# A change to a kernel

A Trainium2 kernel in Tile for eight cores. Each change is traced through the code before it is run; then its result is given, and at the end why.

## The inputs

From the reference program:

~~~python
D_MODEL = 1024
BATCH = 1
SEQ = 512
DEPTH = 1
N_MEM = 256
A_HEADS = 8
A_HEAD_DIM = 64
A_WIDTH = A_HEADS * A_HEAD_DIM
IDX_HEADS = 8
IDX_DIM = 64
TOPK_MAX = 256
Q_BLOCK = 128
CONV_WIDTH = 512
CONV_K = 3
X_HEADS = 4
X_HEAD_DIM = D_MODEL // X_HEADS
D_FF = 2816
ROPE_THETA = 10000.0
EPS = 1e-6
SPLITS = (A_WIDTH, A_HEAD_DIM, A_HEAD_DIM, IDX_HEADS * IDX_DIM, IDX_DIM, IDX_HEADS,
          CONV_WIDTH, CONV_WIDTH, CONV_WIDTH, D_MODEL, D_MODEL)
IN_WIDTH = (A_WIDTH + 2 * A_HEAD_DIM + IDX_HEADS * IDX_DIM + IDX_DIM + IDX_HEADS
            + 3 * CONV_WIDTH + 2 * D_MODEL)
kernel_name = "hybrid_dsa_shortconv_gated_block"
_drawn_inputs = setup_float32
def setup_float32(seed: int = 0) -> dict:
    key = jax.random.key(0)
    ks = iter(jax.random.split(key, 32))
    def w(shape, fan_in):
        return jax.random.normal(next(ks), (DEPTH,) + shape, jnp.float32) * fan_in ** -0.5
    def gain(n):
        return 1.0 + 0.05 * jax.random.normal(next(ks), (DEPTH, n), jnp.float32)
    x = jax.random.normal(next(ks), (BATCH, SEQ, D_MODEL), jnp.float32)
    mem = jax.random.normal(next(ks), (BATCH, N_MEM, D_MODEL), jnp.float32)
    return {
        "x": x,
        "mem": mem,
        "ffn1_pre_g": gain(D_MODEL),
        "ffn1_post_g": gain(D_MODEL),
        "ffn1_w1": w((D_MODEL, D_FF), D_MODEL),
        "ffn1_w3": w((D_MODEL, D_FF), D_MODEL),
        "ffn1_w2": w((D_FF, D_MODEL), D_FF),
        "mix_pre_g": gain(D_MODEL),
        "mix_post_g": gain(D_MODEL),
        "w_in": w((D_MODEL, IN_WIDTH), D_MODEL),
        "conv_w": w((CONV_K, CONV_WIDTH), CONV_K),
        "w_a_out": w((A_WIDTH, D_MODEL), A_WIDTH),
        "w_b_out": w((CONV_WIDTH, D_MODEL), CONV_WIDTH),
        "w_out": w((D_MODEL, D_MODEL), D_MODEL),
        "mem_g": gain(D_MODEL),
        "xattn_pre_g": gain(D_MODEL),
        "xattn_post_g": gain(D_MODEL),
        "xattn_w_q": w((D_MODEL, D_MODEL), D_MODEL),
        "xattn_w_kv": w((D_MODEL, 2 * D_MODEL), D_MODEL),
        "xattn_w_o": w((D_MODEL, D_MODEL), D_MODEL),
        "ffn2_pre_g": gain(D_MODEL),
        "ffn2_post_g": gain(D_MODEL),
        "ffn2_w1": w((D_MODEL, D_FF), D_MODEL),
        "ffn2_w3": w((D_MODEL, D_FF), D_MODEL),
        "ffn2_w2": w((D_FF, D_MODEL), D_FF),
    }
def setup_float32(seed=0):
    import zlib
    import numpy as np
    out = dict(_drawn_inputs(seed))
    spreads = {}
    factors = {'ffn2_pre_g': 3.087, 'ffn2_post_g': 4.123}
    for name, (base, spread) in spreads.items():
        noise = np.random.default_rng([zlib.crc32(name.encode()), seed]).standard_normal(out[name].shape)
        drawn = base * np.exp(spread * noise) if base else spread * noise
        out[name] = __import__('jax').numpy.asarray(drawn.astype(out[name].dtype))
    for name, factor in factors.items():
        out[name] = (out[name] * factor).astype(out[name].dtype)
    return out
def setup_inputs():
    return {k: jnp.asarray(v).astype(jnp.bfloat16) for k, v in setup_float32(0).items()}
~~~

## The kernel

This version passes the check below. Parts that the changes do not touch are left out, as marked.

~~~python
import numpy as np
import ml_dtypes
from concourse import mybir
import concourse.bass as bass
BF = mybir.dt.bfloat16
F32 = mybir.dt.float32
A = mybir.AluOpType
ACTF = mybir.ActivationFunctionType
AX = mybir.AxisListType
P = 128
T = 512
D = 1024
TOK = 64
NDT = 8
# ... lines 15 to 28 left out
def _tables():
    p = np.arange(P)
    ident = np.eye(P, dtype=np.float32)
    dup = (p[:, None] % 64 == p[None, :] % 64).astype(np.float32)
    swap = (p[:, None] == (p[None, :] ^ 32)).astype(np.float32)
    ones = np.ones((P, P), np.float32)
# ... lines 35 to 38 left out
    for r in range(8):
        pos = r * TOK + np.arange(TOK)
# ... lines 41 to 49 left out
def kernel(tc, ins, outs):
    nc = tc.nc
    V, S, G, PE = nc.vector, nc.scalar, nc.gpsimd, nc.tensor
# ... lines 53 to 56 left out
    groups = [list(range(8))]
    pid = nc.sync.partition_id()
    with tc.sbuf_pool(name="keep", bufs=1) as kp, tc.sbuf_pool(name="work", bufs=2) as wp, tc.psum_pool(name="ps", bufs=7) as pp, tc.psum_pool(name="pw", bufs=1) as pwp, tc.manual_schedule():
        def ps(name):
            t = pp.tile([P, 512], F32, tag="ps", name=name)
            return t
        def load(out, in_):
            nc.sync.dma_start(out=out, in_=in_)
        def pieces(w, src, rows, cols, gates=()):
# ... lines 66 to 74 left out
        def warm(n):
            for _ in range(n):
                PE.matmul(wps[:], lhsT=ident, rhs=cb[:], start=True, stop=True)
        def v3(ap):
            return ap.rearrange("p (k t) -> p k t", t=TOK)
        def fl(t):
            return t[:].rearrange("p k t -> p (k t)")
        def bt(r, n=8):
            return r[:].unsqueeze(1).to_broadcast([P, n, TOK])
        def bg(g, n=8):
            return g.unsqueeze(2).to_broadcast([P, n, TOK])
        def small(nm, n=1, dt=F32):
            return wp.tile([P, n], dt, tag=nm, name=nm)
        B0 = kp.tile([P, 4096], BF, name="B0")
        B1 = kp.tile([P, 4096], BF, name="B1")
        B2 = kp.tile([P, 4096], BF, name="B2")
        def halves(b):
            return [b[:, i * 2048:(i + 1) * 2048].rearrange("p (r f) -> p r f", r=8) for i in range(2)]
        def quarters(b):
            return [b[:, i * 1024:(i + 1) * 1024].rearrange("p (r f) -> p r f", r=8) for i in range(4)]
        u1_r, u2_r = halves(B0), halves(B1)
# ... lines 96 to 101 stand in the diff
        load(xo[:], ins["x"][0])
        cb = kp.tile([P, 512], BF, name="cb")
        load(cb[:], cb_d[:, :])
        ident, dup, swap, ones = (cb[:, i * P:(i + 1) * P] for i in range(4))
        gv1 = kp.tile([8, P], BF, name="gv1")
        load(gv1[:], ins["ffn1_pre_g"][0, :].rearrange("(o p) -> o p", p=P))
        gv = kp.tile([76, P], BF, name="gv")
        def ffn_w13(n):
            w1 = kp.tile([P, NDT, FF], BF, tag="w1", name=n + "w1")
            w3 = kp.tile([P, NDT, FF], BF, tag="w3", name=n + "w3")
            s1 = ins[n + "_w1"][0].rearrange("(o p) f -> p o f", p=P)
            s3 = ins[n + "_w3"][0].rearrange("(o p) f -> p o f", p=P)
            for k in range(0, NDT, 2):
# ... lines 115 to 117 left out
        def ffn_w2(n):
            w2 = kp.tile([P, 3, D], BF, tag="w2", name=n + "w2")
            s2 = ins[n + "_w2"][0]
            pieces(w2, s2[0:256, :].rearrange("(o p) f -> p o f", p=P), 2, D)
            for j in range(2):
                load(w2[0:96, 2, j * 512:(j + 1) * 512], s2[256:352, j * 512:(j + 1) * 512])
            return w2
        f1w13 = ffn_w13("ffn1")
        eps_t = kp.tile([P, 2], F32, name="eps_t")
        V.memset(eps_t[:, 0:1], EPS)
        V.memset(eps_t[:, 1:2], 4 * EPS)
        dm = kp.tile([P, 2], F32, name="dm")
# ... lines 130 to 136 stand in the diff
                inc = cc.remote_dma_broadcast_einops(dst, src, remote_sem=s, repeat="R p f -> S p R f")
                cc.wait_inc(s, inc, acquire=[dst])
            def alltoall(dst, src):
# ... lines 140 to 173 stand in the diff
                return w
            memt = [kp.tile([P, D], BF, tag=f"mem{i}", name=f"mem{i}") for i in range(2)]
            for i in range(2):
                for j in range(2):
                    load(memt[i][:, j * 512:(j + 1) * 512], ins["mem"][0, i * P:(i + 1) * P, j * 512:(j + 1) * 512])
            f1w2 = ffn_w2("ffn1")
# ... lines 180 to 182 left out
            w_qa = wload("w_in", 0, 512)
            mask_t = kp.tile([P, T], BF, name="mask_t")
            load(mask_t[:], mask_d[bass.ds(pid, 1), :, :].rearrange("o p f -> (o p) f"))
            w_cv = kp.tile([P, 8, 1024], BF, tag="w_in_1736", name="w_in_1736")
# ... lines 187 to 192 stand in the diff
                order = [(k, m, wi) for k in range(4) for m in range(3) for wi in range(2)]
                order2 = [(k, m, wi) for m in range(3) for wi in range(2) for k in range(4, 8)]
                hid = []
                def mm(k, m, wi):
                    if k == 0:
                        acc[m, wi] = ps(f"{nm}a{m}{wi}")
                    PE.matmul(acc[m, wi][0:msz[m], :], lhsT=(w1, w3)[wi][:, k, m * P:m * P + msz[m]], rhs=rhs(k), start=(k == 0), stop=(k == NDT - 1))
                for o in order:
                    mm(*o)
                if mid:
                    mid()
                for k, m, wi in order2:
# ... lines 205 to 227 stand in the diff
                    self.nm, self.scale, self.eps, self.hb, self.Sx, self.g2 = nm, scale, eps, hb, Sx, g2
                    self.g1 = gcol(g1)
                    self.parts = []
                    self.tt = kp.tile([P, 8, TOK], BF, tag="tt", bufs=1, name=nm + "tt")
                    if g2:
                        self.tg = kp.tile([P, 8, TOK], BF, tag="tg_", bufs=1, name=nm + "tg")
# ... lines 234 to 267 stand in the diff
                    V.tensor_tensor(a[:], a[:], r[:], A.mult)
                    hss = kp.tile([P, TOK], F32, tag="hss", bufs=2, name=nm + "hss")
# ... lines 270 to 280 stand in the diff
                    nm = self.nm
                    m = kp.tile([P, 8, TOK], F32, tag="fs0", name=nm + "m")
                    G.tensor_tensor(m[:], self.tt[:], bt(r), A.mult)
                    h = kp.tile([P, 8, TOK], F32, tag="h", bufs=2, name=nm + "h")
                    G.tensor_tensor(h[:], m[:], hf[:], A.add)
                    return h
            def next_in(h, gname, nm):
                hb = kp.tile([P, 8, TOK], BF, tag="hb", bufs=2, name=nm + "hb")
                G.tensor_copy(hb[:], h[:])
                xg = kp.tile([P, 8, TOK], BF, tag="xg", bufs=2, name=nm + "xg")
                G.tensor_tensor(xg[:], h[:], bg(gcol(gname)), A.mult)
                return hb, xg
            xs = {}
            def own_x():
# ... lines 295 to 310 stand in the diff
                    mj = wp.tile([P, D], BF, tag="w2k", bufs=4, name="mj")
                    S.activation(mj[:], memt[i][:], ACTF.Square, accum_out=mss[:, i:i + 1])
            hid = ffn_a(lambda k: u1_r[k // 4][:, :, (k % 4) * TOK:(k % 4 + 1) * TOK], f1w13, "f1", mem_stats)
            own_x()
            S.activation(mss[:, 2:4], mss[:, 0:2], ACTF.Sqrt, bias=eps_t[:, 0:1], scale=1.0 / D)
            V.reciprocal(mss[:, 2:4], mss[:, 2:4])
            mdg = kp.tile([P, 2, P], BF, name="mdg")
            for i in range(2):
                V.tensor_scalar(mdg[:, i, :], ident, mss[:, 2 + i:3 + i], None, A.mult)
            KO, IO, VO = 0, 640, 64
            wk5t = kp.tile([P, 5, NDT, 128], BF, tag="wk5", name="wk5t")
            wk5 = [wk5t[:, i] for i in range(5)]
            wk_ops = []
            for j, (off, sw) in enumerate(((KO, 0), (IO, 0), (KO, 1), (IO, 1), (VO, 0))):
                for d in range(2):
                    if sw:
                        wk_ops.append((wk5[j][:, :, d * 64:d * 64 + 32], w_kq[:, :, off + 32:off + 64]))
                        wk_ops.append((wk5[j][:, :, d * 64 + 32:d * 64 + 64], w_kq[:, :, off:off + 32]))
                    else:
                        wk_ops.append((wk5[j][:, :, d * 64:d * 64 + 64], w_kq[:, :, off:off + 64]))
            def wk_run(n):
                for _ in range(n):
# ... lines 333 to 338 left out
            def mem_evac():
                for k2, pt in mts:
                    S.copy(mT[:, k2 * 2:k2 * 2 + 2, :].rearrange("p k f -> p (k f)"), pt[:])
                mts.clear()
            def mem_transpose(k2):
                pt = ps("mpt")
                for k in range(2):
# ... lines 346 to 386 stand in the diff
            mem_transpose(3)
            mem_evac()
            def proj(pt, c0, w, col, m, x):
                for k in range(NDT):
                    PE.matmul(pt[0:m, c0:c0 + TOK], lhsT=w[:, k, col:col + m], rhs=x[:, k, :], start=(k == 0), stop=(k == NDT - 1))
            kp5 = ps("kp5")
            for j in range(5):
                proj(kp5, j * TOK, wk5[j], 0, P, hg)
# ... lines 395 to 399 left out
            ka = wp.tile([P, 2, TOK], F32, tag="ka", bufs=1, name="ka")
            kb = wp.tile([P, 2, TOK], F32, tag="kb", bufs=1, name="kb")
            k5 = kp5[:, 0:320].rearrange("p (j t) -> p j t", t=TOK)
            V.tensor_tensor(ka[:], k5[:, 0:2, :], bt(cr, 2), A.mult)
            V.tensor_tensor(kb[:], k5[:, 2:4, :], bt(sr, 2), A.mult)
            V.tensor_tensor(kvx[:, 0:2, :], ka[:], kb[:], A.add)
            V.tensor_tensor(kvx[:, 2, :], k5[:, 4, :], r2[:], A.mult)
            allgather(kvx_r[:], fl(kvx))
# ... lines 408 to 470 left out
            V.scalar_tensor_tensor(sh[:], sc[:], bmax[:], mask_t[:], A.mult, A.add)
            PE.matmul(qsp[:, 256:512], lhsT=swap, rhs=qraw[:, 4:8, :].rearrange("p k t -> p (k t)"), start=True, stop=True)
            cvp = ps("cvp")
            for i in range(8):
                q_proj(cvp, i * TOK, w_cv, i * P, u)
            run(64)
            cv = kp.tile([P, 8, TOK], F32, tag="mem0", name="cv")
            cj = kp.tile([P, T], BF, tag="mA", name="cj")
            cja = kp.tile([P, T], BF, tag="mg", name="cja")
# ... lines 480 to 487 left out
            th2 = small("th2", 2)
            V.tensor_scalar(th2[:], off[:], w / 5, lo0, A.mult, A.add)
            lo = small("lo")
            V.memset(lo[:], lo0)
# ... lines 492 to 498 stand in the diff
                allgather(halo_r[:], halo_s[:].rearrange("p a b -> p (a b)"))
                hs = wp.tile([P, 8, 8], F32, tag="hsel", bufs=1, name="hsel")
                G.tensor_tensor(hs[:], halo_r[:].rearrange("p r f -> p f r"), core_t[:, 128:136].unsqueeze(1).to_broadcast([P, 8, 8]), A.mult)
                G.tensor_tensor(hs[:, :, 0:4], hs[:, :, 0:4], hs[:, :, 4:8], A.add)
                G.tensor_tensor(hs[:, :, 0:2], hs[:, :, 0:2], hs[:, :, 2:4], A.add)
# ... lines 504 to 510 stand in the diff
                G.tensor_tensor(zt[:], cext[:, :, 1:TOK + 1], cw(1), A.mult)
                G.tensor_tensor(z[:], z[:], zt[:], A.add)
                G.tensor_tensor(zt[:], cext[:, :, 2:TOK + 2], cw(2), A.mult)
                G.tensor_tensor(z[:], z[:], zt[:], A.add)
# ... lines 515 to 519 left out
            def ev1():
                cvb = kp.tile([P, 4, TOK], F32, tag="mkv_s", name="cvb")
                S.copy(cvb[:], v3(st["cbp"][:, 0:256]))
                yb = kp.tile([P, 4, TOK], BF, tag="yb", name="yb")
                G.tensor_tensor(yb[:], st["z"][:], cvb[:], A.mult)
# ... lines 525 to 531 left out
            tg = [kp.tile([P, 8, TOK], BF, name=f"tg{i}") for i in range(2)]
# ... lines 533 to 563 left out
            S.activation(cja[:], sh[:], ACTF.Sign, bias=hi[:], scale=-1.0, accum_out=cu[:])
            run(1000)
            w_bo = wload("w_b_out", 0, D, rows=4, tag="wk5")
            w_ao = wload("w_a_out", 0, D, rows=4, tag="w_in_512")
            w_o = wload("w_out", 0, D, tag="w_in_1736")
            w_xq = wload("xattn_w_q", 0, D, tag="w_in_2760")
            w_xo = wload("xattn_w_o", 0, D, tag="w_in_3784")
            f2w13 = ffn_w13("ffn2")
            f2w2 = ffn_w2("ffn2")
            gate(1)
            zz = wp.tile([P, T], F32, tag="w2k", bufs=4, name="zz")
# ... lines 575 to 578 left out
            thr = small("thr")
            V.tensor_scalar(oh[:], io8[:], cu[:], None, A.is_equal)
            j8 = small("j8", 8)
            V.tensor_tensor_reduce(j8[:], oh[:], m8[:], 1.0, 0.0, A.mult, A.add, thr[:])
# ... lines 583 to 589 stand in the diff
                for e in range(2):
                    PE.matmul(vp[e * 64:e * 64 + 64, t * P:(t + 1) * P], lhsT=kvx_r[:, 2 * t + e, 128:192], rhs=ident, start=True, stop=True)
            vN = kp.tile([P, 4, P], BF, name="vN")
            S.copy(vN[:], vp[:].rearrange("p (a b) -> p a b", b=P))
            lps = []
            for j, (b, t0) in enumerate(JS):
                lp = ps("lp")
                PE.matmul(lp[:], lhsT=qT[b:b + 64, 4 + t0:6 + t0, :], rhs=kvx_r[b:b + 64, :, 0:64], start=True, stop=True)
                lps.append(lp)
            mkp = ps("mkp")
            for k in range(NDT):
                PE.matmul(mkp[:, 0:256], lhsT=wkv[:, 0, k, :], rhs=mT[:, k, :], start=(k == 0), stop=(k == NDT - 1))
            for mt in range(2):
                for k in range(NDT):
                    PE.matmul(mkp[:, 256 + mt * P:256 + (mt + 1) * P], lhsT=mT[:, k, mt * P:(mt + 1) * P], rhs=wkv[:, 1, k, :], start=(k == 0), stop=(k == NDT - 1))
            ybp = ps("ybp")
            for t in range(8):
                for k in range(4):
                    PE.matmul(ybp[:, t * TOK:(t + 1) * TOK], lhsT=w_bo[:, k, t * P:(t + 1) * P], rhs=st["yb"][:, k, :], start=(k == 0), stop=(k == 3))
            mB = kp.tile([P, 8, TOK], BF, tag="hid1", name="mB")
# ... lines 610 to 612 left out
                ml = wp.tile([P, T], F32, tag="w2k", bufs=4, name="ml")
# ... lines 614 to 620 left out
            def norm_t(j):
                V.reciprocal(sms[j][:], sms[j][:])
                dg = wp.tile([P, P], BF, tag="dg", name="dg")
                V.tensor_scalar(dg[:], ident, sms[j][:], None, A.mult)
                tp = ps("tp")
                for t in range(4):
                    PE.matmul(tp[:, t * P:(t + 1) * P], lhsT=pes[j][:, t * P:(t + 1) * P], rhs=dg[:], start=True, stop=True)
                return tp
            op_ = ps("op")
            def evac_t(j, tp):
                dst = pTp[:, :, j * P:(j + 1) * P]
                if j % 2 == 0:
                    V.tensor_copy(dst, tp[:].rearrange("p (a b) -> p a b", b=P))
                else:
                    S.copy(dst, tp[:].rearrange("p (a b) -> p a b", b=P))
            def pv(j):
                for t in range(4):
                    PE.matmul(op_[:, j * P:(j + 1) * P], lhsT=vN[:, t, :], rhs=pTp[:, t, j * P:(j + 1) * P], start=(t == 0), stop=(t == 3))
            soft(0)
            soft(1)
# ... lines 641 to 650 stand in the diff
            evac_t(3, t3_)
            warm(2)
            pv(0)
            pv(1)
            pv(2)
            warm(1)
            pv(3)
            oT = kp.tile([P, 4, TOK], BF, tag="oT", name="oT")
            V.tensor_copy(oT[0:64], v3(op_[0:64, 0:256]))
            S.copy(oT[64:128], v3(op_[64:128, 256:512]))
            warm(2)
            V.scalar_tensor_tensor(fl(mB), fl(tg[1]), 1.0, ybp[:], A.add, A.mult)
            mkv_s = kp.tile([P, 512], BF, name="mkv_s")
            S.copy(mkv_s[:], mkp[:])
            allgather(mkv_r, mkv_s[:])
            preload(ACTF.Sqrt, sms[3][0:1, 0:1])
            mA = kp.tile([P, 8, TOK], BF, tag="mA", name="mA")
            mg = kp.tile([P, 8, TOK], BF, tag="mg", name="mg")
            for i in range(2):
                yap = ps("yap")
                for t in range(4):
                    for k in range(4):
                        PE.matmul(yap[:, t * TOK:(t + 1) * TOK], lhsT=w_ao[:, k, (i * 4 + t) * P:(i * 4 + t + 1) * P], rhs=oT[:, k, :], start=(k == 0), stop=(k == 3))
# ... lines 674 to 695 stand in the diff
            preload(ACTF.Exp, r4[0:1, 0:1])
            h2 = N2.residual(r3, h1)
            hb2, xg3 = next_in(h2, "ffn2_pre_g", "h2")
            xq = kp.tile([P, 8, TOK], BF, tag="xq", name="xq")
            for i in range(2):
                xqp = ps("xqp")
                for t in range(4):
                    for k in range(NDT):
                        PE.matmul(xqp[:, t * TOK:(t + 1) * TOK], lhsT=w_xq[:, k, (4 * i + t) * P:(4 * i + t + 1) * P], rhs=ug[:, k, :], start=(k == 0), stop=(k == NDT - 1))
                V.tensor_tensor(xq[:, 4 * i:4 * i + 4], v3(xqp[:, 0:256]), bt(r4, 4), A.mult)
            xls = []
            for i in range(2):
                xl = ps("xl")
                for hh in range(2):
                    o, h = 64 * hh, 2 * i + hh
                    for e in range(2):
                        PE.matmul(xl[o:o + 64, 0:256], lhsT=xq[:, 2 * h + e, :], rhs=mkv_r[:, 2 * h + e, 0:256], start=(e == 0), stop=(e == 1))
                xls.append(xl)
            warm(4)
# ... lines 715 to 719 left out
            for i in range(2):
                V.tensor_reduce(xmx[:, i:i + 1], xls[i][:, 0:256], AX.X, A.max)
                V.tensor_scalar(xmx[:, i:i + 1], xmx[:, i:i + 1], -0.0625, None, A.mult)
                S.activation(xpe[:, i, :], xls[i][:, 0:256], ACTF.Exp, bias=xmx[:, i:i + 1], scale=0.0625, accum_out=xsm[:, i:i + 1])
            preload(ACTF.Sqrt, xsm[0:1, 1:2])
            for i in range(2):
                V.reciprocal(xsm[:, i:i + 1], xsm[:, i:i + 1])
                V.tensor_scalar(xdg[:, i, :], ident, xsm[:, i:i + 1], None, A.mult)
                xtp = ps("xtp")
                for mt in range(2):
                    PE.matmul(xtp[:, mt * P:(mt + 1) * P], lhsT=xpe[:, i, mt * P:(mt + 1) * P], rhs=xdg[:, i, :], start=True, stop=True)
                V.tensor_copy(xpT[:, 2 * i:2 * i + 2, :], xtp[:, 0:256].rearrange("p (a b) -> p a b", b=P))
            warm(2)
            xoa = kp.tile([P, 8, TOK], BF, tag="mA", name="xoa")
            for i in range(2):
                xop2 = ps("xop2")
                for r in range(4):
                    for mt in range(2):
                        PE.matmul(xop2[:, r * TOK:(r + 1) * TOK], lhsT=mkv_r[:, 4 * i + r, 256 + mt * P:256 + (mt + 1) * P], rhs=xpT[:, 2 * i + mt, (r // 2) * 64:(r // 2) * 64 + 64], start=(mt == 0), stop=(mt == 1))
                if i == 0:
                    V.tensor_copy(xoa[:, 0:4], v3(xop2[:, 0:256]))
                else:
                    S.copy(xoa[:, 4:8], v3(xop2[:, 0:256]))
# ... lines 743 to 778 stand in the diff
                for s in range(8):
                    PE.matmul(red[:, 0:P], lhsT=ident, rhs=rvB[2 * a + c][:, s, :], start=(s == 0), stop=(s == 7))
                F = red[:, 0:P].rearrange("p (k t) -> p k t", t=H)
                sq = wp.tile([P, 4, H], BF, tag="sq2", bufs=4, name="n4sq")
                S.activation(sq[:], F, ACTF.Square)
# ... lines 784 to 798 stand in the diff
                        PE.matmul(fp[g * H:(g + 1) * H, i * P:(i + 1) * P], lhsT=h4b[:, a, 2 * g + i, :], rhs=ident, start=True, stop=True, tile_position=(0, g * H))
                fin_s = kp.tile([P, 256], BF, tag=("oT", "yb")[a], name="fin_s")
                V.tensor_copy(fin_s[:], fp[:, 0:256])
                allgather(fin_r[a], fin_s[:])
                for g in range(4):
                    nc.sync.dma_start(out=outs[0][0].rearrange("(r t) d -> t r d", t=TOK)[a * H:(a + 1) * H, :, g * 256:(g + 1) * 256], in_=fin_r[a][g * H:(g + 1) * H])
            up_b(0, 0)
# ... lines 806 to 818 stand in the diff
~~~

## The check

Each version is built for the chip and then run in the instruction-level simulator with its race detector on. The run must end, and the outputs must be finite and agree with the reference within bounds. A version can fail by a data race, a semaphore race, a deadlock, NaN or inf, wrong values, a read of memory that it has not written, or a refusal by the build. The simulator fills memory that was never written with NaN and refuses most reads of bytes that still belong to an earlier tile. Tile gives a tile its slot at its first write; tiles of one tag take their slots in the order in which the code first writes them, while other ready work may be reordered; a deadlock over slots is found when the kernel is built.

## Change 1, to the kernel above

~~~diff
--- before.py
+++ after.py
@@ -96,6 +96,7 @@
         rvA, rvB = quarters(B1), quarters(B2)
         mkv_r = B2[:].rearrange("p (r f) -> p r f", r=8)
         kvx_r = kp.tile([P, 8, 192], BF, name="kvx_r")
+        rr_r = kp.tile([P, 8, TOK], F32, name="rr_r")
         halo_r = kp.tile([P, 8, 8], BF, name="halo_r")
         gnames = ["mem_g", "ffn1_post_g", "mix_pre_g", "mix_post_g", "xattn_pre_g", "xattn_post_g", "ffn2_pre_g", "ffn2_post_g"]
         xo = kp.tile([TOK, D], BF, name="xo")
@@ -130,7 +131,7 @@
         def preload(func, after):
             S.activation(dm[0:1, 0:1], after, func, scale=0.0)
         preload(ACTF.Sqrt, eps_t[0:1, 0:1])
-        with tc.collective(replica_groups=groups, shared_outs=[B0[:], B1[:], B2[:], kvx_r[:], halo_r[:]], sems=18) as cc:
+        with tc.collective(replica_groups=groups, shared_outs=[B0[:], B1[:], B2[:], kvx_r[:], halo_r[:], rr_r[:]], sems=21) as cc:
             sems = list(cc.sems)
             def allgather(dst, src):
                 s = sems.pop(0)
@@ -140,34 +141,45 @@
                 s = sems.pop(0)
                 inc = cc.remote_dma_broadcast_einops(dst, src, remote_sem=s, rearrange="R p S f -> S p R f")
                 cc.wait_inc(s, inc, acquire=[dst])
-            ss = kp.tile([TOK, 4], F32, name="ss")
-            junk = wp.tile([P, D], BF, tag="w2k", bufs=4, name="junk")
-            S.activation(junk[0:TOK, 0:512], xo[:, 0:512], ACTF.Square, accum_out=ss[:, 0:1])
-            V.tensor_tensor_reduce(junk[0:TOK, 512:1024], xo[:, 512:1024], xo[:, 512:1024], 1.0, 0.0, A.mult, A.add, ss[:, 1:2])
-            V.tensor_tensor(ss[:, 2:3], ss[:, 0:1], ss[:, 1:2], A.add)
-            S.activation(ss[:, 3:4], ss[:, 2:3], ACTF.Sqrt, bias=eps_t[0:TOK, 0:1], scale=1.0 / D)
-            V.reciprocal(ss[:, 3:4], ss[:, 3:4])
-            dgx = kp.tile([TOK, TOK], BF, name="dgx")
-            V.tensor_scalar(dgx[:], ident[0:TOK, 0:TOK], ss[:, 3:4], None, A.mult)
             g1p = ps("g1p")
             g1T = kp.tile([P, 8], F32, name="g1T")
-            PE.matmul(g1p[:, 0:8], lhsT=gv1[:, :], rhs=ident[0:8, 0:8], start=True, stop=True)
-            V.tensor_copy(g1T[:], g1p[:, 0:8])
+            u1 = kp.tile([P, 8, TOK], BF, tag="u2", name="u1")
+            xT = kp.tile([P, 8, TOK], BF, tag="hb", bufs=2, name="xT")
+            xsq = kp.tile([P, 8, TOK], BF, tag="u", name="xsq")
             gT = kp.tile([P, 76], F32, name="gT")
+            rr = kp.tile([P, TOK], F32, name="rr")
             def gcol(n):
                 i = gnames.index(n)
                 return gT[:, i * 8:(i + 1) * 8]
-            u1 = kp.tile([P, 8, TOK], BF, tag="u2", name="u1")
+            ups = []
             for i in range(2):
                 up = ps("up")
                 for k in range(4):
-                    PE.matmul(up[:, k * TOK:(k + 1) * TOK], lhsT=xo[:, (i * 4 + k) * P:(i * 4 + k + 1) * P], rhs=dgx[:], start=True, stop=True)
-                V.tensor_tensor(u1[:, i * 4:i * 4 + 4, :], v3(up[:, 0:256]), bg(g1T[:, i * 4:i * 4 + 4], 4), A.mult)
-                allgather(u1_r[i], u1[:, i * 4:i * 4 + 4, :].rearrange("p k t -> p (k t)"))
+                    PE.matmul(up[:, k * TOK:(k + 1) * TOK], lhsT=xo[:, (i * 4 + k) * P:(i * 4 + k + 1) * P], rhs=ident[0:TOK, 0:TOK], start=True, stop=True)
+                ups.append(up)
+                if i == 0:
+                    PE.matmul(g1p[:, 0:8], lhsT=gv1[:, :], rhs=ident[0:8, 0:8], start=True, stop=True)
+                    V.tensor_copy(g1T[:], g1p[:, 0:8])
+                sl = slice(4 * i, 4 * i + 4)
+                V.tensor_tensor(u1[:, sl, :], v3(up[:, 0:256]), bg(g1T[:, sl], 4), A.mult)
+                allgather(u1_r[i], u1[:, sl, :].rearrange("p k t -> p (k t)"))
+                S.activation(xsq[:, sl, :], v3(up[:, 0:256]), ACTF.Square)
+            sxp = ps("sxp")
+            for k in range(NDT):
+                PE.matmul(sxp[:, 0:TOK], lhsT=ones, rhs=xsq[:, k, :], start=(k == 0), stop=(k == NDT - 1))
+            S.activation(rr[:], sxp[:, 0:TOK], ACTF.Sqrt, bias=eps_t[:, 0:1], scale=1.0 / D)
+            preload(ACTF.Silu, rr[0:1, 0:1])
+            V.reciprocal(rr[:], rr[:])
+            allgather(rr_r[:], rr[:])
+            Sx = kp.tile([P, TOK], F32, tag="hss", bufs=2, name="Sx")
+            V.tensor_copy(Sx[:], sxp[:, 0:TOK])
+            for i in range(2):
+                V.tensor_copy(xT[:, 4 * i:4 * i + 4, :], v3(ups[i][:, 0:256]))
+            R_all = rr_r[:].rearrange("p r f -> p (r f)")
+            warm(6)
             for i, n in enumerate(gnames):
                 S.dma_start(out=gv[i * 8:(i + 1) * 8, :], in_=ins[n][0, :].rearrange("(o p) -> o p", p=P))
             S.dma_start(out=gv[64:76, :], in_=ins["conv_w"][0].rearrange("k (c p) -> (k c) p", p=P))
-            preload(ACTF.Silu, ss[0:1, 3:4])
             def wload(name, lo, hi, rows=8, tag=None, gates=()):
                 w = kp.tile([P, rows, hi - lo], BF, tag=tag or f"{name}_{lo}", name=f"{name}_{lo}")
                 pieces(w, ins[name][0][:, lo:hi].rearrange("(o p) f -> p o f", p=P), rows, hi - lo, gates)
@@ -187,6 +199,7 @@
             s_cv = ins["w_in"][0][:, 1736:2760].rearrange("(o p) f -> p o f", p=P)
             pieces(w_cv, s_cv, 4, 1024)
             msz = (128, 128, 96)
+            CH = ((0, 2), (2, 2), (4, 2), (6, 1), (7, 1))
             def ffn_a(rhs, w13, nm, mid=None):
                 w1, w3 = w13
                 acc = {}
@@ -205,23 +218,45 @@
                     mm(k, m, wi)
                     if (k, wi) == (7, 1):
                         sl = wp.tile([P, T], F32, tag="w2k", bufs=4, name=nm + "silu")
-                        S.activation(sl[0:msz[m], :], acc[m, 0][0:msz[m], :], ACTF.Silu)
+                        hb_ = wp.tile([P, T], F32, tag="w2k", bufs=4, name=nm + "hb")
                         h = kp.tile([P, T], BF, tag=f"hid{m}", name=f"{nm}hid{m}")
-                        V.tensor_tensor(h[0:msz[m], :], sl[0:msz[m], :], acc[m, 1][0:msz[m], :], A.mult)
+                        n = msz[m]
+                        for q in range(2 if m == 2 else 1):
+                            cs = slice(q * 256, q * 256 + 256) if m == 2 else slice(0, 512)
+                            V.tensor_tensor(sl[0:n, cs], acc[m, 0][0:n, cs], R_all[0:n, cs], A.mult)
+                            S.activation(sl[0:n, cs], sl[0:n, cs], ACTF.Silu)
+                        V.tensor_tensor(hb_[0:n, :], acc[m, 1][0:n, :], R_all[0:n, :], A.mult)
+                        for q in range(2 if m == 2 else 1):
+                            cs = slice(q * 256, q * 256 + 256) if m == 2 else slice(0, 512)
+                            V.tensor_tensor(h[0:n, cs], sl[0:n, cs], hb_[0:n, cs], A.mult)
                         hid.append(h)
                 preload(ACTF.Sqrt, sl[0:1, 0:1])
                 return hid
             f1fs = {}
-            def ffn_b(hid, w2, rv, nm, c):
-                fs = kp.tile([P, 8, 2, TOK], BF, tag=f"fs{c}", name=f"{nm}fs{c}")
-                po = [ps(f"{nm}o{i}") for i in range(2)]
+            fs3 = []
+            def rv1(c):
+                d0, n = CH[c]
+                return B1[:, d0 * 512:(d0 + n) * 512].rearrange("p (r f) -> p r f", r=8)
+            def ffn_b(hid, w2, c):
+                d0, n = CH[c]
+                if c < 3:
+                    fs = kp.tile([P, 8, n, TOK], BF, tag=f"fs{c}", name=f"f1fs{c}")[:]
+                else:
+                    if c == 3:
+                        fs3.append(kp.tile([P, 2, 8, 1, TOK], BF, tag="fs3", name="f1fs3"))
+                    fs = fs3[0][:, c - 3]
+                po = [ps(f"f1o{i}") for i in range(n)]
                 for m in range(3):
-                    for i in range(2):
-                        dt = c * 2 + i
-                        PE.matmul(po[i][:], lhsT=w2[0:msz[m], m, dt * P:(dt + 1) * P], rhs=hid[m][0:msz[m], :], start=(m == 0), stop=(m == 2))
-                V.tensor_copy(fs[:, :, 0, :], po[0][:].rearrange("p (r t) -> p r t", t=TOK))
-                S.copy(fs[:, :, 1, :], po[1][:].rearrange("p (r t) -> p r t", t=TOK))
-                alltoall(rv[c], fs[:].rearrange("p r i t -> p r (i t)"))
+                    for i in range(n):
+                        PE.matmul(po[i][:], lhsT=w2[0:msz[m], m, (d0 + i) * P:(d0 + i + 1) * P], rhs=hid[m][0:msz[m], :], start=(m == 0), stop=(m == 2))
+                src = [p_[:].rearrange("p (r t) -> p r t", t=TOK) for p_ in po]
+                if n == 2:
+                    V.tensor_copy(fs[:, :, 0, :], src[0])
+                    S.copy(fs[:, :, 1, :], src[1])
+                else:
+                    V.tensor_copy(fs[:, 0:4, 0, :], src[0][:, 0:4])
+                    S.copy(fs[:, 4:8, 0, :], src[0][:, 4:8])
+                alltoall(rv1(c), fs.rearrange("p r i t -> p r (i t)"))
                 f1fs[c] = fs
             class Norm:
                 def __init__(self, nm, g1, scale, eps, hb, Sx, g2):
@@ -234,34 +269,43 @@
                         self.st12 = ps(nm + "st12")
                     self.st0 = ps(nm + "st0")
                 def chunk(self, c, F):
-                    nm, sl = self.nm, slice(2 * c, 2 * c + 2)
+                    nm, (d0, n) = self.nm, CH[c]
+                    sl = slice(d0, d0 + n)
                     sq = wp.tile([P, 2, TOK], BF, tag="sq2", bufs=4, name=nm + "sq")
-                    S.activation(sq[:], v3(F), ACTF.Square)
-                    V.scalar_tensor_tensor(self.tt[:, sl, :], v3(F), self.scale, bg(self.g1[:, sl], 2), A.mult, A.mult)
+                    S.activation(sq[:, 0:n], v3(F), ACTF.Square)
+                    V.scalar_tensor_tensor(self.tt[:, sl, :], v3(F), self.scale, bg(self.g1[:, sl], n), A.mult, A.mult)
                     pr = None
                     if self.g2:
                         pr = wp.tile([P, 2, 2, TOK], BF, tag="pr", bufs=4, name=nm + "pr")
-                        V.tensor_tensor(pr[:, :, 0, :], self.tt[:, sl, :], self.hb[:, sl, :], A.mult)
-                        V.tensor_tensor(pr[:, :, 1, :], self.tt[:, sl, :], self.tt[:, sl, :], A.mult)
-                        G.tensor_tensor(self.tg[:, sl, :], self.tt[:, sl, :], bg(gcol(self.g2)[:, sl], 2), A.mult)
+                        V.tensor_tensor(pr[:, 0:n, 0, :], self.tt[:, sl, :], self.hb[:, sl, :], A.mult)
+                        V.tensor_tensor(pr[:, 0:n, 1, :], self.tt[:, sl, :], self.tt[:, sl, :], A.mult)
+                        G.tensor_tensor(self.tg[:, sl, :], self.tt[:, sl, :], bg(gcol(self.g2)[:, sl], n), A.mult)
                     self.parts.append((sq, pr))
                 def stats(self, c):
                     sq, pr = self.parts[c]
-                    for i in range(2):
-                        PE.matmul(self.st0[:, 0:TOK], lhsT=ones, rhs=sq[:, i, :], start=(c == 0 and i == 0), stop=(c == 3 and i == 1))
+                    n, last = CH[c][1], len(CH) - 1
+                    for i in range(n):
+                        PE.matmul(self.st0[:, 0:TOK], lhsT=ones, rhs=sq[:, i, :], start=(c == 0 and i == 0), stop=(c == last))
                     if self.g2:
-                        for i in range(2):
-                            PE.matmul(self.st12[:, 0:2 * TOK], lhsT=ones, rhs=pr[:, i, :, :], start=(c == 0 and i == 0), stop=(c == 3 and i == 1))
+                        for i in range(n):
+                            PE.matmul(self.st12[:, 0:2 * TOK], lhsT=ones, rhs=pr[:, i, :, :], start=(c == 0 and i == 0), stop=(c == last))
                 def rstd(self):
                     r = kp.tile([P, TOK], F32, tag="rstd", bufs=2, name=self.nm + "r")
                     S.activation(r[:], self.st0[:, 0:TOK], ACTF.Sqrt, bias=eps_t[:, self.eps:self.eps + 1], scale=1.0 / D)
                     V.reciprocal(r[:], r[:])
                     return r
-                def finish(self, xg):
+                def finish(self, xg, ready=None):
                     nm = self.nm
                     r = self.rstd()
                     rb = small("nrb", TOK, BF)
                     V.tensor_copy(rb[:], r[:])
+                    hg = kp.tile([P, 8, TOK], BF, tag="hg", bufs=1, name=nm + "hg")
+                    for i in range(2):
+                        sl = slice(4 * i, 4 * i + 4)
+                        V.tensor_tensor(hg[:, sl], self.tg[:, sl], bt(rb, 4), A.mult)
+                        V.tensor_tensor(hg[:, sl], hg[:, sl], xg[:, sl], A.add)
+                        if ready:
+                            ready(i, hg)
                     a = small("na", TOK)
                     V.tensor_tensor(a[:], self.st12[:, TOK:2 * TOK], r[:], A.mult)
                     V.scalar_tensor_tensor(a[:], self.st12[:, 0:TOK], 2.0, a[:], A.mult, A.add)
@@ -270,11 +314,6 @@
                     V.tensor_tensor(hss[:], a[:], self.Sx[:], A.add)
                     r2 = kp.tile([P, TOK], F32, tag="rstd2", bufs=2, name=nm + "r2")
                     S.activation(r2[:], hss[:], ACTF.Sqrt, bias=eps_t[:, 0:1], scale=1.0 / D)
-                    hg = kp.tile([P, 8, TOK], BF, tag="hg", bufs=1, name=nm + "hg")
-                    for i in range(2):
-                        sl = slice(4 * i, 4 * i + 4)
-                        V.tensor_tensor(hg[:, sl], self.tg[:, sl], bt(rb, 4), A.mult)
-                        V.tensor_tensor(hg[:, sl], hg[:, sl], xg[:, sl], A.add)
                     V.reciprocal(r2[:], r2[:])
                     return hg, r2, r, hss
                 def residual(self, r, hf):
@@ -295,16 +334,9 @@
                 gvp = ps("gvp")
                 PE.matmul(gvp[:, 0:76], lhsT=gv[:, :], rhs=ident[0:76, 0:76], start=True, stop=True)
                 V.tensor_copy(gT[:], gvp[:, 0:76])
-                xop = ps("xop")
-                for k in range(NDT):
-                    PE.matmul(xop[:, k * TOK:(k + 1) * TOK], lhsT=xo[:, k * P:(k + 1) * P], rhs=ident[0:TOK, 0:TOK], start=True, stop=True)
-                xT = kp.tile([P, 8, TOK], BF, tag="hb", bufs=2, name="xT")
-                V.tensor_copy(xT[:], v3(xop[:]))
-                xsq = kp.tile([P, 8, TOK], BF, tag="u", name="xsq")
-                G.tensor_tensor(xsq[:], xT[:], xT[:], A.mult)
                 xg1 = kp.tile([P, 8, TOK], BF, tag="xg", bufs=2, name="xg1")
                 G.tensor_tensor(xg1[:], xT[:], bg(gcol("mix_pre_g")), A.mult)
-                xs.update(xT=xT, xsq=xsq, xg=xg1)
+                xs.update(xg=xg1)
             mss = kp.tile([P, 4], F32, name="mss")
             def mem_stats():
                 for i in range(2):
@@ -346,41 +378,44 @@
                     for i in range(2):
                         PE.matmul(pt[:, k * 256 + i * P:k * 256 + (i + 1) * P], lhsT=memt[i][:, (k2 * 2 + k) * P:(k2 * 2 + k + 1) * P], rhs=mdg[:, i, :], start=True, stop=True)
                 mts.append((k2, pt))
-            ffn_b(hid, f1w2, rvA, "f1", 0)
+            ffn_b(hid, f1w2, 0)
             wk_run(4)
-            ffn_b(hid, f1w2, rvA, "f1", 1)
+            ffn_b(hid, f1w2, 1)
             wk_run(5)
-            ffn_b(hid, f1w2, rvA, "f1", 2)
+            ffn_b(hid, f1w2, 2)
             wk_run(5)
-            sxp = ps("sxp")
-            for k in range(NDT):
-                PE.matmul(sxp[:, 0:TOK], lhsT=ones, rhs=xs["xsq"][:, k, :], start=(k == 0), stop=(k == NDT - 1))
-            Sx = kp.tile([P, TOK], F32, tag="hss", bufs=2, name="Sx")
-            V.tensor_copy(Sx[:], sxp[:, 0:TOK])
-            N1 = Norm("n1", "ffn1_post_g", 0.5, 0, xs["xT"], Sx, "mix_pre_g")
+            N1 = Norm("n1", "ffn1_post_g", 0.5, 0, xT, Sx, "mix_pre_g")
             reds = {}
-            def fc(N, rv, c):
+            def fc(c):
+                d0, n = CH[c]
                 red = ps("red")
-                reds[c] = red
+                rv = rv1(c)
                 for s in range(8):
-                    PE.matmul(red[:, 0:P], lhsT=ident, rhs=rv[c][:, s, :], start=(s == 0), stop=(s == 7))
-                N.chunk(c, red[:, 0:P])
-            fc(N1, rvA, 0)
-            ffn_b(hid, f1w2, rvA, "f1", 3)
-            S.copy(w_cv[0:1, 4, 0:1], f1fs[3][0:1, 0, 1, 0:1])
+                    PE.matmul(red[:, 0:n * TOK], lhsT=ident, rhs=rv[:, s, :], start=(s == 0), stop=(s == 7))
+                N1.chunk(c, red[:, 0:n * TOK])
+            ffn_b(hid, f1w2, 3)
+            fc(0)
+            ffn_b(hid, f1w2, 4)
+            S.copy(w_cv[0:1, 4, 0:1], f1fs[4][0:1, 4, 0, 0:1])
             pieces(w_cv[:, 4:8], s_cv[:, 4:8], 4, 1024)
             w_cb = wload("w_in", 1224, 1736)
             w_g = [wload("w_in", 2760, 3784)]
-            fc(N1, rvA, 1)
+            fc(1)
             N1.stats(0)
-            fc(N1, rvA, 2)
+            warm(1)
+            fc(2)
             N1.stats(1)
-            fc(N1, rvA, 3)
+            warm(1)
+            fc(3)
             N1.stats(2)
+            warm(1)
+            fc(4)
             N1.stats(3)
+            N1.stats(4)
             mem_transpose(0)
             mem_transpose(1)
             mem_transpose(2)
+            warm(2)
             hg, r2, r1, hss1 = N1.finish(xs["xg"])
             preload(ACTF.Exp, r2[0:1, 0:1])
             mem_evac()
@@ -492,7 +527,7 @@
             st = {}
             def ev0():
                 S.copy(cv[:], v3(cvp[:]))
-                cext = kp.tile([P, 4, TOK + 2], F32, name="cext")
+                cext = kp.tile([P, 4, TOK + 2], F32, tag="hid1", name="cext")
                 G.tensor_tensor(cext[:, :, 2:], cv[:, 0:4, :], cv[:, 4:8, :], A.mult)
                 halo_s = kp.tile([P, 4, 2], BF, name="halo_s")
                 G.tensor_copy(halo_s[:], cext[:, :, TOK:TOK + 2])
@@ -504,7 +539,7 @@
                 G.tensor_tensor(cext[:, :, 0:2], hs[:, :, 0].rearrange("p (a b) -> p a b", b=2), hs[:, :, 1].rearrange("p (a b) -> p a b", b=2), A.add)
                 cwv = gT[:, 64:76]
                 z = kp.tile([P, 4, TOK], F32, tag="xq", name="z")
-                zt = wp.tile([P, 4, TOK], F32, tag="zt", bufs=1, name="zt")
+                zt = kp.tile([P, 4, TOK], F32, tag="hid0", name="zt")
                 def cw(j):
                     return cwv[:, j * 4:(j + 1) * 4].unsqueeze(2).to_broadcast([P, 4, TOK])
                 G.tensor_tensor(z[:], cext[:, :, 0:TOK], cw(0), A.mult)
@@ -583,7 +618,7 @@
             V.tensor_tensor(thr[:], thr[:], lo[:], A.max)
             mb = kp.tile([P, T], BF, name="mb")
             V.tensor_scalar(mb[:], sh[:], thr[:], -1e30, A.is_lt, A.mult)
-            h1 = N1.residual(r1, xs["xT"])
+            h1 = N1.residual(r1, xT)
             hb1, xg2 = next_in(h1, "xattn_pre_g", "h1")
             vp = ps("vp")
             for t in range(4):
@@ -641,10 +676,9 @@
             soft(2)
             t0_ = norm_t(0)
             soft(3)
-            warm(1)
             t1_ = norm_t(1)
+            evac_t(0, t0_)
             t2_ = norm_t(2)
-            evac_t(0, t0_)
             t3_ = norm_t(3)
             evac_t(1, t1_)
             evac_t(2, t2_)
@@ -674,22 +708,17 @@
                 sl = slice(4 * i, 4 * i + 4)
                 V.scalar_tensor_tensor(mA[:, sl, :].rearrange("p k t -> p (k t)"), tg[0][:, sl, :].rearrange("p k t -> p (k t)"), 1.0, yap[:, 0:256], A.add, A.mult)
                 V.tensor_tensor(mg[:, sl, :], mA[:, sl, :], mB[:, sl, :], A.add)
-            def dense(w, rhs, nm, N=None, nwarm=5):
-                pt = None if N else ps(nm)
-                for t in range(8):
-                    if N and t % 2 == 0:
-                        pt = ps(nm)
-                    o = (t % 2 if N else t) * TOK
-                    for k in range(NDT):
-                        PE.matmul(pt[:, o:o + TOK], lhsT=w[:, k, t * P:(t + 1) * P], rhs=rhs[:, k, :], start=(k == 0), stop=(k == NDT - 1))
-                    if N and t % 2:
-                        N.chunk(t // 2, pt[:, 0:P])
-                        if t > 1:
-                            N.stats(t // 2 - 1)
-                if N:
-                    N.stats(3)
-                    warm(nwarm)
-                return pt
+            def dense(w, rhs, nm, N, nwarm=5):
+                for c, (d0, n) in enumerate(CH):
+                    pt = ps(nm)
+                    for i in range(n):
+                        for k in range(NDT):
+                            PE.matmul(pt[:, i * TOK:(i + 1) * TOK], lhsT=w[:, k, (d0 + i) * P:(d0 + i + 1) * P], rhs=rhs[:, k, :], start=(k == 0), stop=(k == NDT - 1))
+                    N.chunk(c, pt[:, 0:n * TOK])
+                    if c:
+                        N.stats(c - 1)
+                N.stats(len(CH) - 1)
+                warm(nwarm)
             N2 = Norm("n2", "mix_post_g", 1.0, 1, hb1, hss1, "xattn_pre_g")
             dense(w_o, mg, "M", N2)
             ug, r4, r3, hss2 = N2.finish(xg2)
@@ -743,36 +772,49 @@
             warm(1)
             N3 = Norm("n3", "xattn_post_g", 1.0, 0, hb2, hss2, "ffn2_pre_g")
             dense(w_xo, xoa, "C", N3, 22)
-            fg, r6, r5, _ = N3.finish(xg3)
+            fg, r6, r5, _ = N3.finish(xg3, lambda i, t: allgather(u2_r[i], t[:, i * 4:i * 4 + 4, :].rearrange("p k t -> p (k t)")))
             preload(ACTF.Silu, r6[0:1, 0:1])
-            u2 = kp.tile([P, 8, TOK], BF, tag="u2", name="u2")
-            for i in range(2):
-                V.tensor_tensor(u2[:, i * 4:i * 4 + 4, :], fg[:, i * 4:i * 4 + 4, :], bt(r6, 4), A.mult)
-                allgather(u2_r[i], u2[:, i * 4:(i + 1) * 4, :].rearrange("p k t -> p (k t)"))
+            allgather(rr_r[:], r6[:])
             h3 = N3.residual(r5, h2)
             hid = ffn_a(lambda k: u2_r[k // 4][:, :, (k % 4) * TOK:(k % 4 + 1) * TOK], f2w13, "f2")
             g4 = gcol("ffn2_post_g")
             fin_r = halves(B0)
             H = 32
-            sts = [ps(f"n4st{i}") for i in range(2)]
+            sts = {}
             parts = {}
             tt4 = kp.tile([P, 2, 8, H], BF, tag="tt", name="tt4")
             h4b = kp.tile([P, 2, 8, H], BF, tag="hg", name="h4b")
             h3v = h3[:].rearrange("p k (a t) -> p a k t", a=2)
-            def up_b(a, c):
+            def up_b(a, c, mid=None):
                 fs = kp.tile([P, 8, 4, H], BF, tag=f"fs{2 * a + c}", name=f"f2fs{a}{c}")
-                for i in range(2):
-                    po = ps("f2o")
-                    for e in range(2):
-                        dt = c * 4 + i * 2 + e
-                        for m in range(3):
-                            PE.matmul(po[:, e * 256:(e + 1) * 256], lhsT=f2w2[0:msz[m], m, dt * P:(dt + 1) * P],
-                                      rhs=hid[m][0:msz[m], :].rearrange("p (r t) -> p r t", t=TOK)[:, :, a * H:(a + 1) * H], start=(m == 0), stop=(m == 2))
-                    src = po[:].rearrange("p (e r t) -> p r e t", e=2, t=H)
-                    if i == 0:
-                        V.tensor_copy(fs[:, :, 0:2, :], src)
+                def mm(po, dt, m):
+                    PE.matmul(po, lhsT=f2w2[0:msz[m], m, dt * P:(dt + 1) * P],
+                              rhs=hid[m][0:msz[m], :].rearrange("p (r t) -> p r t", t=TOK)[:, :, a * H:(a + 1) * H], start=(m == 0), stop=(m == 2))
+                def evac(i, src):
+                    if i % 2 == 0:
+                        V.tensor_copy(fs[:, :, i:i + src.shape[2], :], src)
                     else:
-                        S.copy(fs[:, :, 2:4, :], src)
+                        S.copy(fs[:, :, i:i + src.shape[2], :], src)
+                if (a, c) == (0, 0):
+                    pos = [ps("f2o") for _ in range(4)]
+                    for m in range(3):
+                        for i in range(4):
+                            mm(pos[i][:, 0:256], i, m)
+                    for i in range(4):
+                        evac(i, pos[i][:, 0:256].rearrange("p (e r t) -> p r e t", e=1, t=H))
+                else:
+                    for i in range(2):
+                        po = ps("f2o")
+                        for e in range(2):
+                            for m in range(3):
+                                mm(po[:, e * 256:(e + 1) * 256], c * 4 + i * 2 + e, m)
+                        src = po[:].rearrange("p (e r t) -> p r e t", e=2, t=H)
+                        if i == 0:
+                            V.tensor_copy(fs[:, :, 0:2, :], src)
+                        else:
+                            S.copy(fs[:, :, 2:4, :], src)
+                        if mid and i == 0:
+                            mid()
                 alltoall(rvB[2 * a + c], fs[:].rearrange("p r i t -> p r (i t)"))
             def red_b(a, c):
                 red = ps("red")
@@ -784,15 +826,18 @@
                 V.scalar_tensor_tensor(tt4[:, a, 4 * c:4 * c + 4, :], F, 0.5, g4[:, 4 * c:4 * c + 4].unsqueeze(2).to_broadcast([P, 4, H]), A.mult, A.mult)
                 parts[a, c] = sq
             def stat_b(a, c):
+                if c == 0:
+                    sts[a] = ps(f"n4st{a}")
                 for i in range(4):
                     PE.matmul(sts[a][:, 0:H], lhsT=ones, rhs=parts[a, c][:, i, :], start=(c == 0 and i == 0), stop=(c == 1 and i == 3))
-            def fin_b(a):
+            def fin_a(a):
                 r7 = kp.tile([P, H], F32, tag="rstd", bufs=2, name="r7")
                 S.activation(r7[:], sts[a][:, 0:H], ACTF.Sqrt, bias=eps_t[:, 0:1], scale=1.0 / D)
                 V.reciprocal(r7[:], r7[:])
                 h4t = wp.tile([P, 8, H], F32, tag="q1", bufs=1, name="h4t")
                 V.tensor_tensor(h4t[:], tt4[:, a], r7[:].unsqueeze(1).to_broadcast([P, 8, H]), A.mult)
                 V.tensor_tensor(h4b[:, a], h4t[:], h3v[:, a], A.add)
+            def fin_b(a):
                 fp = ps("fp")
                 for g in range(4):
                     for i in range(2):
@@ -806,13 +851,14 @@
             up_b(0, 1)
             up_b(1, 0)
             red_b(0, 0)
-            up_b(1, 1)
+            up_b(1, 1, lambda: red_b(0, 1))
             stat_b(0, 0)
-            red_b(0, 1)
             stat_b(0, 1)
             red_b(1, 0)
-            fin_b(0)
+            fin_a(0)
             stat_b(1, 0)
             red_b(1, 1)
+            fin_b(0)
             stat_b(1, 1)
+            fin_a(1)
             fin_b(1)
~~~

### Trace

1. Hunks in order.
- New `rr_r` [P,8,64] F32 (2048 B per partition); `shared_outs` gains it; `sems` 18→21.
- Entry: no early rstd. `up` transposes raw `xo`, `u1 = x*g1`, `xsq` on S, `sxp`/`rr`/`Sx`/`xT` move up, `rr` is gathered, `warm(6)`.
- `ffn_a`: both accumulators are multiplied by `R_all`; `hb_` joins tag `w2k`.
- `CH` splits 8 d-tiles as 2,2,2,1,1; `ffn_b`, `rv1`, `Norm.chunk`, `stats`, `fc`, `dense` follow it.
- `finish` makes `hg` early and takes a `ready` hook.
- `cext` goes to tag `hid1`, `zt` to `hid0`; `evac_t(0)` moves up.
- FFN2: gathers `hg` and `r6`; `up_b`, `stat_b`, `fin_a`/`fin_b` are reordered.

2. Do the semaphores suffice? Printed collectives before: u1 2, ffn1 4, kvx 1, halo 1, mkv 1, u2 2, ffn2 4, fin 2 = 17 against 18. After: one `rr` gather, one more ffn1 chunk, one `r6` gather = 20 against 21. The same margin of one covers any unseen collective that passed before.

3. Entry PSUM, seven `ps` slots. First writes: up0, g1p, up1, sxp, four banks. `ups` keeps up0 and up1 until `V.tensor_copy(xT[...], v3(ups[i]...))`, printed before `ffn_a`. The six `acc` banks take the three free slots, then three of those four as S and V finish. None of these readers depends on `acc`, so no cycle forms.

4. Are the entry values right? `lhsT=xo[:, 128 cols]` is [64,128] and `rhs=ident[0:64,0:64]`, so `up` holds x transposed. `ones` times `xsq` puts the same sum on every partition; `rr = 1/sqrt(sum/D+eps)` is therefore per token. `preload(ACTF.Silu, rr[0:1,0:1])` reads `rr` after the Sqrt wrote it, and the in-place reciprocal follows as a tracked write. `rr` is read by the gather only after that.

5. Does `R_all` line up with `acc` columns? The gather writes "S p R f", so column is 64*rank+token. `rhs(k)` is `u1_r[..][:, :, 64 cols]`, also rank then token. The rstd factor commutes with W1 and W3, so `silu(R*a)*(R*b)` is the old value up to rounding. Each V multiply by `R_all` has one PSUM and one SBUF input, legal by the Trainium skill's PSUM page.

6. Tag `w2k`, four slots in FFN1: mj0, mj1, sl0, hb0, sl1 (over mj0), hb1 (mj1), sl2 (over sl0), hb2 (hb0). sl2 needs the multiply making `h` for m=0, earlier on V. For m=2, q=0 and 1 cover columns 0–255 and 256–511, rows 0–95. Every column is written before it is read.

7. Can a peer's second write of `rr_r` hit a core still reading FFN1's `R_all`? A peer sends `r6` only after `N3`, hence after receiving this core's FFN1 chunks. Chunk 0 contracts `hid[0..2]`, each of which consumed its `R_all` reads. The data chain orders it. FFN1's chunk reads of B1 likewise precede this core's kvx send, on which peers depend before writing `u2_r`.

8. Chunk geometry: `rv1` gives 0–1024, 1024–2048, 2048–3072, 3072–3584, 3584–4096, filling B1 exactly; f is 128,128,128,64,64. `fs3` is one [P,2,8,1,64] tile (2048 B); c=3 uses half 0 and c=4 half 1, disjoint. `f1fs[4][0:1,4,0,0:1]` is written by `S.copy(fs[:, 4:8, 0, :], ...)` before the gate reads it.

9. For n=1, V and S read one PSUM bank, which would be `PSUM_COLLISION` if simultaneous. Tile serializes a same-bank pair of two engines within a tensor, so these two reads are ordered; the same holds for `up` and `sxp`.

10. Norm trips. c=0: two matmuls, start on the first. c=2: neither flag. c=4: n=1, start False, stop True. `sq2` and `pr` have four buffers for five chunks: chunk 4 reuses chunk 0's, freed by `stats(0)`. In the FFN1 tail `stats(0)` precedes `fc(4)`; in `dense` it is issued at c=1. No wait on a later instruction. `st0` and `st12` sit in separate banks, so their starts do not clear each other.

11. `finish`: `hg` reads `tg`, `rb` and `xg`, all written earlier. For N3 `ready(0, hg)` sends columns 0–255 while V writes the other half. `u2_r[i]` is [P,8,256] per half, matching the source. `r6` is gathered after its reciprocal. `h4b` later takes tag `hg` and must wait for the remote read, which Tile tracks as an accessor; FFN2 supplies that progress.

12. Slot moves: `cext` is 4*66*4 = 1056 B in `hid1`, above the 1024 B of the others; a tag is sized to its largest tile. Order f1hid1, cext, mB, f2hid1: cext's last reader is the z arithmetic, which does not depend on mB. `zt` is 1024 B in `hid0`. Other holders of `hid0` in omitted lines cannot be seen. Space: about +2304 and +32 against −1056, −1024, and the removed `dgx` and `ss`; growth is small.

13. FFN2: `up_b(0,0)` uses four banks, i=0..3 as dt, `src` [P,8,1,32]; `shape[2]` is 1 so `fs[:, :, i:i+1]` matches. In `up_b(1,1)` `mid` runs `red_b(0,1)`, needing the exchange of `up_b(0,1)`, which every peer issues earlier. `parts[0,1]` exists before `stat_b(0,1)`; `sts[a]` is created at c=0; `fin_a(a)` follows both stats and precedes `fin_b(a)`.

14. Attention: `evac_t(0)` comes after `norm_t(0)` and releases a bank sooner; `pv` still follows all four. `warm(6)` uses `wps`, whose definition is in left-out lines, as might be uses of `ss` or `xs["xT"]`; printed uses are all replaced.

15. Weighing: no printed fault remains. The riskiest new access is the second gather into `rr_r`, closed by the chain from `R_all` through `h` and `alltoall(rv1(c), ...)`. The residue is omitted lines (`wps`, `hid0`). The forecast is a pass.

Verdict before the run: it passes the check (chance of passing: 83 in 100).

### Result

The version passed the check.

## Why change 1 passed

A near version produced NaN or inf:

~~~text
concourse.bass_interp.WorkerFailure: Worker process crashed during simulation: 3 (exit code 1)
Worker 3 raised bass_rust.NonfiniteError: rr_148 has 128 nan elements, 0.78125%
~~~

From that version to this one:

~~~diff
--- before.py
+++ after.py
@@ -97,5 +97,5 @@
         mkv_r = B2[:].rearrange("p (r f) -> p r f", r=8)
         kvx_r = kp.tile([P, 8, 192], BF, name="kvx_r")
-        rr_r = kp.tile([P, 8, 2 * TOK], BF, name="rr_r")
+        rr_r = kp.tile([P, 8, TOK], F32, name="rr_r")
         halo_r = kp.tile([P, 8, 8], BF, name="halo_r")
         gnames = ["mem_g", "ffn1_post_g", "mix_pre_g", "mix_post_g", "xattn_pre_g", "xattn_post_g", "ffn2_pre_g", "ffn2_post_g"]
@@ -171,10 +171,10 @@
             preload(ACTF.Silu, rr[0:1, 0:1])
             V.reciprocal(rr[:], rr[:])
-            allgather(rr_r[:], rr[:].bitcast(BF))
+            allgather(rr_r[:], rr[:])
             Sx = kp.tile([P, TOK], F32, tag="hss", bufs=2, name="Sx")
             V.tensor_copy(Sx[:], sxp[:, 0:TOK])
             for i in range(2):
                 V.tensor_copy(xT[:, 4 * i:4 * i + 4, :], v3(ups[i][:, 0:256]))
-            R_all = rr_r[:].rearrange("p r f -> p (r f)").bitcast(F32)
+            R_all = rr_r[:].rearrange("p r f -> p (r f)")
             warm(6)
             for i, n in enumerate(gnames):
@@ -775,5 +775,5 @@
             fg, r6, r5, _ = N3.finish(xg3, lambda i, t: allgather(u2_r[i], t[:, i * 4:i * 4 + 4, :].rearrange("p k t -> p (k t)")))
             preload(ACTF.Silu, r6[0:1, 0:1])
-            allgather(rr_r[:], r6[:].bitcast(BF))
+            allgather(rr_r[:], r6[:])
             h3 = N3.residual(r5, h2)
             hid = ffn_a(lambda k: u2_r[k // 4][:, :, (k % 4) * TOK:(k % 4 + 1) * TOK], f2w13, "f2")
~~~

The place most likely to break is the new gather of `rr`, which carries the 1/rms that used to stay local in `ss`. It holds because `rr_r` is F32 and `allgather(rr_r[:], rr[:])` passes the reciprocals at the dtype in which they were written, so each element checked is an ordinary finite 1/rms.

The near version sent `rr[:].bitcast(BF)`. That view is 128 partitions by 128 halves, 16384 elements; 128 of them are 0.78125%, exactly the message. `sxp` uses `ones` as lhsT, so every partition holds the same row. The count therefore fits one bf16 column: the low half of one token's fp32 value, whose bits happen to spell a NaN. The fp32 number itself is finite, because this version computes `rr` with the same lines and passes; the high half, which holds its sign and exponent, is then finite too. `R_all` would have reinterpreted the two halves as that fp32 number. That elements are tested for finiteness at the view's dtype follows from the message's percentage and from the pass once the bitcasts are gone. The `r6` gather carried the same view; the near run stopped before showing it.

The rest holds too: `R_all` columns run rank then token like `rhs(k)`, and a peer's `r6` push follows this core's `R_all` reads through `h` and `alltoall(rv1(c), ...)`.

On a chip. No chip run of this version is shown, and a pass in the simulator leaves that open.

The trace in hindsight. Steps 4, 5 and 7 decided the pass: values, column order and reuse of `rr_r`. Step 2's 17 and 20 collectives recount correctly, as do step 12's 1056 and 2304 bytes. The gap is dtype: step 1 records `rr_r` as F32, but no step compares the gather's source and destination dtypes or asks what a bf16 view would show the finiteness check, which is what the near run broke on. Step 15 put the risk in the second gather's timing instead. Steps 12 and 14 left `hid0` holders, `wps` and possible uses of `ss` to left-out lines; the pass settles these for the build and simulator.

To carry over. When a change sends fp32 data through a collective, check the dtype of the view on both sides: a bf16 bitcast of finite fp32 values can contain halves that a finiteness check reads as NaN.
